# A change to a kernel

A Trainium2 kernel in raw Bass. Each change is traced through the code before it is run; then its result is given, and at the end why.

## The inputs

From the reference program:

~~~python
D_MODEL = 1024
BATCH = 1
SEQ = 512
DEPTH = 1
CHUNK = 128
SGU_HEADS = 8
SGU_HEAD_DIM = D_MODEL // SGU_HEADS
SGU_WIDTH = SGU_HEADS * SGU_HEAD_DIM
POOL_WINDOWS = (2, 4, 8, 16)
POOL_GROUPS = len(POOL_WINDOWS)
POOL_WIDTH = D_MODEL
POOL_GROUP_DIM = POOL_WIDTH // POOL_GROUPS
N_BRANCHES = 2
SPLIT_SGU = 2 * SGU_WIDTH
SPLIT_POOL = SPLIT_SGU + POOL_WIDTH
IN_WIDTH = SPLIT_POOL + N_BRANCHES * D_MODEL
N_EXPERTS = 16
N_EXPERT_GROUPS = 4
EXPERTS_PER_GROUP = N_EXPERTS // N_EXPERT_GROUPS
TOP_K = 2
D_EXPERT = D_MODEL // 2
N_MOD = 6
EPS = 1e-6
kernel_name = 'hybrid_sgu_pool_grouped_moe_adaln'
_drawn_inputs = setup_inputs
def setup_inputs(seed: int = 0) -> dict:
    key = jax.random.key(seed)
    ks = jax.random.split(key, 24)
    f32 = jnp.float32
    nrm = lambda k, shape, s: jax.random.normal(k, shape, f32) * s
    L, D = DEPTH, D_MODEL
    return {
        'x': nrm(ks[0], (BATCH, SEQ, D), 1.0),
        'c': nrm(ks[1], (BATCH, D), 1.0),
        'w_ada': nrm(ks[2], (L, D, N_MOD * D), 0.5 * D ** -0.5),
        'b_ada': nrm(ks[3], (L, N_MOD * D), 0.02),
        'norm_mix_g': 1.0 + nrm(ks[4], (L, D), 0.02),
        'w_in': nrm(ks[5], (L, D, IN_WIDTH), D ** -0.5),
        'v_norm_g': 1.0 + nrm(ks[6], (L, SGU_WIDTH), 0.02),
        'sgu_w': nrm(ks[7], (L, SGU_HEADS, CHUNK, CHUNK), CHUNK ** -0.5),
        'sgu_b': 1.0 + nrm(ks[8], (L, SGU_HEADS, CHUNK), 0.1),
        'pool_w': nrm(ks[9], (L, POOL_GROUPS, POOL_GROUP_DIM, POOL_GROUP_DIM), POOL_GROUP_DIM ** -0.5),
        'pool_scale': 1.0 + nrm(ks[10], (L, POOL_WIDTH), 0.1),
        'w_branch_a': nrm(ks[11], (L, SGU_WIDTH, D), SGU_WIDTH ** -0.5),
        'w_branch_b': nrm(ks[12], (L, POOL_WIDTH, D), POOL_WIDTH ** -0.5),
        'w_out': nrm(ks[13], (L, D, D), D ** -0.5),
        'norm_ffn_g': 1.0 + nrm(ks[14], (L, D), 0.02),
        'router_w': nrm(ks[15], (D, N_EXPERTS), D ** -0.5),
        'router_bias': nrm(ks[16], (N_EXPERTS,), 0.01),
        'w_exp_gate': nrm(ks[17], (L, N_EXPERTS, D, D_EXPERT), D ** -0.5),
        'w_exp_up': nrm(ks[18], (L, N_EXPERTS, D, D_EXPERT), D ** -0.5),
        'w_exp_down': nrm(ks[19], (L, N_EXPERTS, D_EXPERT, D), D_EXPERT ** -0.5),
        'final_norm_g': 1.0 + nrm(ks[20], (D,), 0.02),
    }
def setup_inputs(seed=0):
    import zlib
    import numpy as np
    out = dict(_drawn_inputs(seed))
    spreads = {}
    factors = {'norm_mix_g': 6.159,
     'v_norm_g': 17.753,
     'final_norm_g': 8.116,
     'norm_ffn_g': 8.0,
     'router_bias': 4.248}
    for name, (base, spread) in spreads.items():
        noise = np.random.default_rng([zlib.crc32(name.encode()), seed]).standard_normal(out[name].shape)
        drawn = base * np.exp(spread * noise) if base else spread * noise
        out[name] = jnp.asarray(drawn.astype(out[name].dtype))
    for name, factor in factors.items():
        out[name] = (out[name] * factor).astype(out[name].dtype)
    return out
~~~

## The kernel

This version passes the check below. Parts that the changes do not touch are left out, as marked.

~~~python
from contextlib import ExitStack
import concourse.bass as bass
from concourse import mybir
F32 = mybir.dt.float32
F32R = mybir.dt.float32r
I32 = mybir.dt.int32
ALU = mybir.AluOpType
ACT = mybir.ActivationFunctionType
AX_X = mybir.AxisListType.X
ds = bass.ds
P = 128
SEQ = 512
NT = SEQ // P
D = 1024
ND = D // P
NH = 8
E = 16
# ... lines 18 to 22 left out
CH = 2048
CC = CH // ND
RING_A = 4
RING = 6
V0, U0, P0, G0, O0 = 0, 4, 8, 12, 28
M0 = 32
# ... lines 29 to 35 left out
TILES_MAX = E + 8
LAST_BANK = 2
SKIP = 2048
LEAST = 1.1754943508222875e-38
FIN_X = (4, 5, 6, 8)
def tokens_moe_kernel(nc, A, out):
# ... lines 42 to 56 left out
    with ctx:
        def sb(name, shape, dt=F32):
            return ctx.enter_context(nc.sbuf_tensor(name, shape, dt))
        def sem(name):
            return ctx.enter_context(nc.semaphore(name))
        ps = ctx.enter_context(nc.psum_tensor("ps", [P, 8, 512], F32))
        ident = sb("ident", [P, P])
        ones = sb("ones", [P, P])
        before = sb("before", [P, P])
        signal = sb("signal", [1, RING, E])
        raw = sb("raw", [P, RING, CH])
        wsplit = sb("wsplit", [P, RING, 2, CH], F32R)
        with nc.sbuf_tensor("hT", [P, 2, ND, SEQ], F32R) as hT:
            pass
        hgT = sb("hgT", [P, 2, ND, P], F32R)
        aT = sb("aT", [P, 2, NF, P], F32R)
        aT_last = hgT[:, :, 0:NF, :]
        with nc.sbuf_tensor("below_tail", [P, 3 * D], F32), nc.sbuf_tensor("tail_sel", [P, 2, SEQ], F32R) as tail_sel:
            pass
        with nc.sbuf_tensor("below_sel", [P, 3 * D], F32), nc.sbuf_tensor("sel", [P, NT, P], F32R) as sel:
# ... lines 77 to 82 stand in the diff
        ones_r = sb("ones_r", [P, P], F32R)
        r_mask = sb("r_mask", [P, (NT + 1) * E], F32R)
        router = sb("router", [P, ND, E])
        cols = sb("cols", [P, 48])
        c_silu = sb("c_silu", [P, ND])
        mod_cols = sb("mod_cols", [P, 16])
        gain = sb("gain", [P, ND])
# ... lines 90 to 97 left out
        pos1 = sb("pos1", [P, NT, E])
        info = sb("info", [P, NT, E, 4], F32R)
        base = sb("base", [P, TILES_MAX])
        expert_of = sb("expert_of", [P, 32], I32)
        weights_of = sb("weights_of", [P, 2, TILES_MAX], I32)
        row_w = sb("row_w", [P, TILES_MAX])
        row_dest = sb("row_dest", [P, TILES_MAX], I32)
        tok_idx = sb("tok_idx", [P, 1], I32)
# ... lines 106 to 115 left out
        hf = raw[:, 4:6, :].rearrange("p s (t d) -> p (s t) d", d=D)
# ... lines 117 to 136 left out
        rows_in = sem("rows_in")
        x_in = [sem(f"x_in{t}") for t in range(NT)]
        wnat_in, bsb_in, router_in, bb_in = map(sem, ("wnat_in", "bsb_in", "router_in", "bb_in"))
        bias_in, wpool_in, gff_in, x_again = map(sem, ("bias_in", "wpool_in", "gff_in", "x_again"))
        landed = [sem(f"landed{s}") for s in range(RING)]
        hi_ready, lo_ready, chunk_used, ada_used, ada_step = map(
            sem, ("hi_ready", "lo_ready", "chunk_used", "ada_used", "ada_step"))
        consts, pool_step, causal, cols_t, cols_ready, c_ready = map(
            sem, ("consts", "pool_step", "causal", "cols_t", "cols_ready", "c_ready"))
        maccb_zero, rms_ready, xT_saved = map(sem, ("maccb_zero", "rms_ready", "xT_saved"))
        ws_t, ws_ready, squares, xhat_ready, xT_t, mod_mm, mod_ready, gain_ready = map(
            sem, ("ws_t", "ws_ready", "squares", "xhat_ready", "xT_t", "mod_mm", "mod_ready", "gain_ready"))
        h_aff, h_hi, h_lo = map(sem, ("h_aff", "h_hi", "h_lo"))
        chain, rooted = sem("chain"), sem("rooted")
        v_gelu, v_centred, v_square, v_ready, u_ready = map(
            sem, ("v_gelu", "v_centred", "v_square", "v_ready", "u_ready"))
        s_mm, ya_f, ya_hi, ya_lo = map(sem, ("s_mm", "ya_f", "ya_hi", "ya_lo"))
        z_ready, pooled_ready, mix_mm, yb_hi, yb_lo = map(
            sem, ("z_ready", "pooled_ready", "mix_mm", "yb_hi", "yb_lo"))
        gate_ready, merge_a, merge_t, merge_b, m_hi, m_lo = map(
            sem, ("gate_ready", "merge_a", "merge_t", "merge_b", "m_hi", "m_lo"))
        row_mm, row_ready, o_tile, x2_half = map(sem, ("row_mm", "row_ready", "o_tile", "x2_half"))
# ... lines 159 to 164 stand in the diff
            sem, ("silu_ready", "a_ready", "a_trans", "aT_hi", "aT_lo", "y_ready", "dest_ready", "scattered"))
        gfin_in, fin_x, fin_sq, fin_gain, fin_rms_ready, fin_ready, fin_scaled, out_done = map(
            sem, ("gfin_in", "fin_x", "fin_sq", "fin_gain", "fin_rms_ready", "fin_ready", "fin_scaled", "out_done"))
        y_zero, zero_row, hg_zero, tail_sel_ready, tail_hi, tail_lo, tail_mm = map(
            sem, ("y_zero", "zero_row", "hg_zero", "tail_sel_ready", "tail_hi", "tail_lo", "tail_mm"))
        y_in = [sem(f"y_in{t}") for t in range(NT)]
# ... lines 171 to 186 left out
        r_d3, r_p3, r_sel3, r_m3 = map(te_view, (r_d, r_p, r_sel, r_m))
        r_4, r_4b, r_4c = (small(NT) for _ in range(3))
# ... lines 189 to 194 left out
        sub_ready = sem("sub_ready")
        def mix_hi(act, activation, i):
            for j in range(2):
                m = 2 * (3 - i) + j
                act.wait_ge(mix_mm, 2 * i + j + 1)
                activation(yb[:, 0, m, :], ps[:, 2 * i + j, :], ACT.Copy,
                           scale=cols[:, 24 + m:25 + m]).then_inc(yb_hi, 1)
        def mix_lo(dve, V, i):
            for j in range(2):
                m = 2 * (3 - i) + j
                dve.wait_ge(yb_hi, 2 * i + j + 1)
# ... lines 206 to 211 stand in the diff
                if t >= 2:
                    act.wait_ge(logits_mm, t - 1)
                activation(hfT[:, t % 2, 4 * half:4 * half + 4, :].rearrange("p k m -> p (k m)"),
                           ps[:, 5 * (t % 2) + half, :], ACT.Copy).then_inc(hfT_ready, 1)
        block = ctx.enter_context(nc.Block())
        def split_slot(n):
            if n == M0 - 1:
# ... lines 219 to 221 left out
            return n % 2 if n < M0 else (n - M0 + 2) % RING
        def raw_place(n):
            if n < U0:
                r = V_PLACE[n]
            else:
                r = RAW_V + n if n < G0 else (RAW_O + n - O0 if n >= O0 else None)
            return r % RING_A, 16 * (r // RING_A + 1)
        def wait_reg(engine, semaphore, value, least=1):
            if not isinstance(value, int):
                value = engine.to_reg(value)
            engine.wait_ge(semaphore, least)
            engine.wait_ge(semaphore, value)
        @block.sync
        def _(sp):
# ... lines 236 to 261 left out
            sp.wait_ge(lo_ready, 1)
# ... lines 263 to 267 left out
            sp.wait_ge(lo_ready, 2)
            load_v(3)
            sp.wait_ge(zero_row, 1)
            for t in range(NT):
                sp.dma_start(y_pairs[t].rearrange("p (a n) -> p a n", n=D),
                             wsT.unsqueeze(1).broadcast_to([P, 2, D])).then_inc(y_zero, 16)
            sp.dma_start(wnat.rearrange("p (h j) -> p h j", h=NH),
                         A["sgu_w"][0].rearrange("h i j -> i h j")).then_inc(wnat_in, 16)
            for n in range(U0, G0):
                if n < U0 + 2:
                    sp.wait_ge(ada_used, n - U0 + 7)
                else:
                    sp.wait_ge(lo_ready, n - RING_A + 1)
# ... lines 281 to 288 left out
            with sp.Fori(0, 4) as q:
                for j, (w, c0) in enumerate(((w_in, 3 * D), (w_a, 0), (w_in, 4 * D), (w_b, 0))):
                    wait_reg(sp, lo_ready, q * 4 + (P0 + 1 + j))
                    wait_reg(sp, ada_used, q * 4 + (5 + j))
                    load(j, w[:, :, ds(q * CC + c0, CC)], ND)
                for j in range(4):
                    wait_reg(sp, lo_ready, q * 4 + (G0 + 1 + j))
                    load(j, w_ada[:, :, ds(q * (4 * CC) + (2 * D + j * CC), CC)], ND)
# ... lines 297 to 300 left out
            sp.wait_ge(m_lo, ND)
            sp.dma_start(mx[:, :].rearrange("p (t d) -> p t d", t=NT), x_rows).then_inc(x_again, 16)
            sp.wait_ge(lo_ready, O0 + 1)
            sp.dma_start(gff, A["norm_ffn_g"][0].partition_broadcast(P)).then_inc(gff_in, 16)
            for c in range(2):
                sp.wait_ge(lo_ready, M0 - 1 + c)
                load(c + 2, w_gate[0, :, 4 * c:4 * c + 4, :], 4)
            load(1, w_gate[1, :, 4:8, :], 4)
            for c in range(2):
                sp.wait_ge(lo_ready, M0 + 1 + c)
                load(c + 2, w_up[1, :, 4 * c:4 * c + 4, :], 4)
            for t in range(NT):
                sp.wait_ge(hf_ready, t + 1)
# ... lines 314 to 319 stand in the diff
            for c in range(2):
                sp.wait_ge(lo_ready, M0 + 3 + c)
                load(c + 4, w_down[0, :, 2 * c:2 * c + 2, :], 2)
            def part(i, table, chunks, source):
                new = sp.value_load(weights_of[0:1, 0, ds(table, 1)], min_val=0, max_val=1)
                again = sp.value_load(weights_of[0:1, 1, ds(table, 1)], min_val=0, max_val=1)
                with sp.If(new > 0):
                    for c in chunks:
                        wait_reg(sp, lo_ready, i * 6 + (25 + c))
                        src, k = source(c)
                        load(c, src.rearrange("a p k f -> (a p) k f"), k)
                with sp.If(again > 0):
                    for c in chunks:
                        wait_reg(sp, lo_ready, i * 6 + (25 + c))
                        sp.dma_start(signal[:, c, :], A["router_bias"]).then_inc(landed[c], 16)
            sp.wait_ge(tiles_ready, 1)
            tiles = sp.value_load(expert_of[0:1, 31:32], min_val=0, max_val=7) + E
            with sp.Fori(2, tiles) as i:
# ... lines 338 to 343 left out
            for c in range(2):
                wait_reg(sp, lo_ready, tiles * 6 + (25 + c))
# ... lines 346 to 352 left out
        def _(pool):
# ... lines 354 to 362 left out
            g.iota(tok_i[:, :], pattern=[[P, NT]], base=0, channel_multiplier=1).then_inc(pool_step, 1)
# ... lines 364 to 368 left out
            g.affine_select(out=beats[:, :, :], in_=beats[:, :, :], compare_op=ALU.is_ge, fill=0.0, base=0,
                            pattern=[[-1, EG], [1, EG]], channel_multiplier=0).then_inc(pool_step, 1)
            pool.wait_ge(pool_step, 2)
            g.affine_select(out=beats[:, :, :], in_=beats[:, :, :], compare_op=ALU.is_ge, fill=LEAST, base=0,
                            pattern=[[1, EG], [-1, EG]], channel_multiplier=0)
            g.tensor_copy(iota1[:, :], iota_i[:, :])
# ... lines 375 to 377 left out
            g.affine_select(out=w_ihj, in_=w_ihj, compare_op=ALU.is_ge, fill=0.0, base=0,
                            pattern=[[0, NH], [-1, P]], channel_multiplier=1).then_inc(causal, 1)
            for h in range(NH):
                pool.wait_ge(ya_hi, h + 1)
                g.tensor_tensor(ya[:, 1, h, :], u[:, h, :], ya[:, 0, h, :].bitcast(F32),
                                ALU.subtract).then_inc(ya_lo, 1)
            pool.wait_ge(mix_mm, NH)
            g.memset(macc_b, 0.0).then_inc(maccb_zero, 1)
            pool.wait_ge(maccb_zero, 1)
# ... lines 387 to 393 stand in the diff
            def scatter(j):
                wait_reg(pool, y_ready, j + 1)
                wait_reg(pool, dest_ready, j + 1)
# ... lines 397 to 399 left out
            for c in range(2):
                pool.wait_ge(hi_ready, M0 + c + 1)
                pool.wait_ge(lo_ready, M0 + c)
                g.tensor_tensor(wsplit[:, c + 2, 1, :], raw[:, c + 2, :], wsplit[:, c + 2, 0, :].bitcast(F32),
                                ALU.subtract).then_inc(lo_ready, 1)
            pool.wait_ge(row_ready, 4)
            for t in range(NT - 1):
                pool.wait_ge(hf_scaled, t + 1)
                g.tensor_tensor(hf[:, t, :], hf[:, t, :], shf, ALU.add).then_inc(hf_ready, 1)
            pool.wait_ge(hf_saved, 16 * NT)
# ... lines 410 to 416 stand in the diff
            pool.wait_ge(tiles_ready, 1)
            tiles = pool.value_load(expert_of[0:1, 31:32], min_val=0, max_val=7) + E
# ... lines 419 to 425 stand in the diff
            for t in range(NT):
                pool.wait_ge(y_in[t], 16)
                pool.dma_start(x_tiles[:, t, :], y_pairs[t][:, D:2 * D], accum_op=ALU.add).then_inc(y_in[t], 16)
# ... lines 429 to 433 left out
        def _(act):
            A_ = nc.scalar.activation
            def hi(n, slot, count, used=None):
                act.wait_ge(landed[slot], count)
                if used is not None:
                    act.wait_ge(chunk_used, used)
                A_(wsplit[:, n, 0, :], raw[:, slot, :], ACT.Copy).then_inc(hi_ready, 1)
            def square_root(col, n):
                A_(root[:, 0:n], stats[:, col:col + n], ACT.Sqrt, bias=eps_col[:, 0:1],
# ... lines 443 to 446 left out
            A_(c_silu[:, :], cols[:, 0:ND], ACT.Silu).then_inc(c_ready, 1)
            act.wait_ge(consts, 1)
            root_table(0)
            for t in range(NT):
# ... lines 451 to 453 left out
                A_(raw[:, 5, 0:D], x_tiles[:, t, :], ACT.Square, accum_out=stats[:, t:t + 1]).then_inc(squares, 1)
# ... lines 455 to 457 left out
            for t in range(NT):
                A_(x_tiles[:, t, :], x_tiles[:, t, :], ACT.Copy, scale=stats[:, t:t + 1]).then_inc(xhat_ready, 1)
            act.wait_ge(xT_t, NT)
            for b in range(2):
                A_(xT_late[:, 2 * b:2 * b + 2, :], ps[:, 2 * b:2 * b + 2, :], ACT.Copy).then_inc(xT_saved, 1)
            hi(split_slot(0), *raw_place(0))
            def h_affine(k):
                act.wait_ge(gain_ready, k // 4 + 1)
                x_k = ps[:, 4 + k, :] if k < 4 else xT_late[:, k - 4, :]
                A_(x_k, x_k, ACT.Identity, scale=gain[:, k:k + 1], bias=mod_cols[:, k:k + 1]).then_inc(h_aff, 1)
            def h_high(k):
                x_k = ps[:, 4 + k, :] if k < 4 else xT_late[:, k - 4, :]
                act.wait_ge(h_aff, k + 1)
                A_(hT[:, 0, k, :], x_k, ACT.Copy).then_inc(h_hi, 1)
# ... lines 472 to 484 left out
            for n in range(V0, G0):
# ... lines 486 to 488 left out
                if n < U0 and n % 2:
                    act.wait_ge(chunk_used, n + 1)
# ... lines 491 to 501 left out
                if n == U0 + 1:
                    act.wait_ge(ws_t, 1)
                    act.wait_ge(y_zero, 16 * NT)
                    A_(wsT, ps[:, 6:8, :].rearrange("p b n -> p (b n)"), ACT.Copy).then_inc(ws_ready, 1)
                    act.wait_ge(ws_ready, 1)
                    act.dma_start(bsb, A["sgu_b"][0].rearrange("h i -> (h i)").partition_broadcast(P)).then_inc(bsb_in, 16)
                if U0 <= n < P0:
                    act.wait_ge(chunk_used, n + 1)
                    for m in range(2 * (n - U0), 2 * (n - U0) + 2):
                        if m == 0:
                            act.wait_ge(xT_t, NT)
                        A_(u[:, m, :], ps[:, m, :], ACT.Gelu_apprx_tanh).then_inc(u_ready, 1)
                if n == P0:
                    for h in range(NH):
# ... lines 516 to 518 left out
                        A_(ya[:, 0, h, :], u[:, h, :], ACT.Copy).then_inc(ya_hi, 1)
                if n > P0 + 1:
                    mix_hi(act, A_, n - P0 - 2)
                if n >= P0:
                    i = n - P0
                    act.wait_ge(chunk_used, n + 1)
                    act.wait_ge(ya_lo, NH)
                    act.wait_ge(s_mm, NH)
                    for j in range(2):
                        if i:
                            act.wait_ge(pooled_ready, 2 * i + j - 1)
                        A_(z[j][:, 16:], ps[:, 2 * i + j, :], ACT.Copy).then_inc(z_ready, 1)
            mix_hi(act, A_, 2)
            mix_hi(act, A_, 3)
            with act.Fori(0, 4) as q:
                def hi_next(j):
                    act.wait_ge(landed[(j + 1) % 4], (q * 2 + (RAW_G // 4 + 1 + (2 if j == 3 else 0))) * 16)
                    act.wait_ge(chunk_used, q * 4 + (G0 + j))
                    A_(wsplit[:, (j + 1) % 2, 0, :], raw[:, (j + 1) % 4, :], ACT.Copy).then_inc(hi_ready, 1)
                hi_next(0)
                act.wait_ge(chunk_used, q * 4 + (G0 + 1))
                for b in range(2):
                    A_(sig_a[:, b, :], ps[:, b, :], ACT.Sigmoid).then_inc(gate_ready, 1)
                hi_next(1)
                hi_next(2)
                act.wait_ge(chunk_used, q * 4 + (G0 + 3))
                for b in range(2):
                    A_(sig_b[:, b, :], ps[:, 4 + b, :], ACT.Sigmoid).then_inc(gate_ready, 1)
                hi_next(3)
            act.wait_ge(chunk_used, G0 + 15)
            for k in range(ND):
                act.wait_ge(merge_b, k + 1)
                A_(hT[:, 0, k, :], merged[:, k, :], ACT.Copy).then_inc(m_hi, 1)
            root_table(1)
            for n in range(O0 + 1, O0 + 4):
# ... lines 554 to 559 stand in the diff
                    turned(act, A_, 1)
                act.wait_ge(x2_half, 2 * t + 2)
                A_(hf[:, t, :], x_tiles[:, t, :], ACT.Square, accum_out=stats[:, 24 + t:25 + t]).then_inc(sq2, 1)
# ... lines 563 to 570 stand in the diff
                hi(c + 4, c + 4, 16, M0)
            def rows_hi(j):
                act.wait_ge(hg_t, j + 1)
                A_(hgT[:, 0, :, :].rearrange("p k m -> p (k m)"), ps[:, 2:4, :].rearrange("p b n -> p (b n)"),
                   ACT.Copy).then_inc(hg_hi, 1)
            def silu(i, gate_used):
                act.wait_ge(chunk_used, gate_used)
                act.wait_ge(a_ready, i)
                A_(act_g, ps[:, 0, :], ACT.Silu).then_inc(silu_ready, 1)
            def a_hi(i):
                act.wait_ge(a_trans, i + 1)
                A_(aT[:, 0, :, :].rearrange("p k m -> p (k m)"), ps[:, 4, :], ACT.Copy).then_inc(aT_hi, 1)
            def tile(i, gate_used):
                def hi_c(c):
                    act.wait_ge(landed[c], (i + (2, 2, 3, 3, 2, 2)[c] + (13 if c < 4 else 0)) * 16)
                    act.wait_ge(chunk_used, i * 6 + (31 + c))
                    A_(wsplit[:, c, 0, :], raw[:, c, :], ACT.Copy).then_inc(hi_ready, 1)
                hi_c(0)
                hi_c(1)
                silu(i, gate_used)
                hi_c(2)
                hi_c(3)
                rows_hi(i + 1)
# ... lines 594 to 600 stand in the diff
            tiles = act.value_load(expert_of[0:1, 31:32], min_val=0, max_val=7) + E
            with act.Fori(2, tiles - 1) as i:
                tile(i, i * 6 + 32)
            def last_hi(c):
                act.wait_ge(landed[c], tiles * 16 + 14 * 16)
                act.wait_ge(chunk_used, tiles * 6 + (25 + c))
                A_(wsplit[:, c, 0, :], raw[:, c, :], ACT.Copy).then_inc(hi_ready, 1)
            last_hi(0)
            silu(tiles - 1, tiles * 6 + 26)
            last_hi(1)
            act.wait_ge(a_trans, tiles)
            A_(aT_last[:, 0, :, :].rearrange("p k m -> p (k m)"), ps[:, 4, :], ACT.Copy).then_inc(aT_hi, 1)
            root_table(2)
            act.wait_ge(y_ready, tiles - 1)
            act.wait_ge(chunk_used, tiles * 6 + 28)
            A_(y_hi[0].rearrange("p (b n) -> p b n", b=2), ps[:, 5:7, :], ACT.Copy).then_inc(tail_hi, 1)
            for half in range(2):
                act.wait_ge(y_ready, tiles + half)
                A_(y_hi[1][:, half * 512:half * 512 + 512], ps[:, LAST_BANK + half, :], ACT.Copy).then_inc(tail_hi, 1)
# ... lines 620 to 635 left out
        def _(dve):
            V = nc.vector
            steps = [0]
            def step(ins):
                steps[0] += 1
                ins.then_inc(chain, 1)
            def done():
                dve.wait_ge(chain, steps[0])
            def lo(n, slot):
                V.tensor_tensor(wsplit[:, n, 1, :], raw[:, slot, :], wsplit[:, n, 0, :].bitcast(F32),
                                ALU.subtract).then_inc(lo_ready, 1)
            def lo_n(n, slot):
                dve.wait_ge(hi_ready, n + 1)
                lo(split_slot(n), slot)
# ... lines 650 to 688 left out
            def ada(acc, slot, a):
                for k in range(ND):
                    ins = V.scalar_tensor_tensor(out=acc, in0=raw[:, slot, k * CC:(k + 1) * CC],
# ... lines 692 to 703 left out
            def ada_head(i):
# ... lines 705 to 709 left out
                for k in range(4):
                    w_k, c_k = raw[:, r % RING_A, k * 512:(k + 1) * 512], c_silu[:, 4 * (i % 2) + k:4 * (i % 2) + k + 1]
                    if k == 0 and i % 2 == 0:
                        ins = V.tensor_scalar(acc, w_k, c_k, None, ALU.mult)
                    else:
                        ins = V.scalar_tensor_tensor(out=acc, in0=w_k, scalar=c_k, in1=acc, op0=ALU.mult, op1=ALU.add)
# ... lines 716 to 752 left out
            for n in range(V0, G0):
# ... lines 754 to 784 left out
                if n >= P0:
# ... lines 786 to 789 left out
                    for j in range(2):
                        dve.wait_ge(z_ready, 2 * i + j + 1)
                        src, d, turn = z[j], 1, 0
                        while d < w:
# ... lines 794 to 798 left out
                            src, d, turn = dst, 2 * d, 1 - turn
# ... lines 800 to 815 left out
            def merged_lo(k):
                dve.wait_ge(m_hi, k + 1)
                V.tensor_tensor(hT[:, 1, k, :], merged[:, k, :], hT[:, 0, k, :].bitcast(F32),
                                ALU.subtract).then_inc(m_lo, 1)
            def gate_round(q, last=False):
# ... lines 821 to 829 left out
                dve.wait_ge(chunk_used, q * 4 + (G0 + 2))
# ... lines 831 to 842 left out
                dve.wait_ge(chunk_used, q * 4 + (G0 + 4))
# ... lines 844 to 856 left out
            dve.wait_ge(lo_ready, O0 + 1)
# ... lines 858 to 863 left out
            for b in range(4):
                dve.wait_ge(row_mm, b + 5)
                c = slice((b % 2) * 512, (b % 2) * 512 + 512)
                if b < 2:
                    ins = V.scalar_tensor_tensor(out=gff[:, c], in0=ps[:, b, :], scalar=1.0, in1=gff[:, c],
                                                 op0=ALU.add, op1=ALU.mult)
                else:
                    ins = V.tensor_copy(gf[:, c], ps[:, b, :])
                ins.then_inc(row_ready, 1)
# ... lines 873 to 881 left out
            def normed(t):
                dve.wait_ge(sq2, t + 1)
                root_inverse_1(t)
                V.scalar_tensor_tensor(out=hf[:, t, :], in0=x_tiles[:, t, :], scalar=stats[:, 24 + t:25 + t],
                                       in1=gff, op0=ALU.mult, op1=ALU.mult).then_inc(hf_scaled, 1)
            lo_n(O0 + 3, 3)
            def mixed(t, half):
                if t < NT - 1:
                    dve.wait_ge(o_tile, 2 * t + half + 1)
                else:
                    dve.wait_ge(chunk_used, M0 - 1 + half)
# ... lines 893 to 899 left out
                if t < NT - 1:
                    mixed(t + 1, 0)
                normed(t)
# ... lines 903 to 908 stand in the diff
                                 ALU.add))
            step(V.memset(r_m_all[:, NT * E:], 0.0))
            step(V.tensor_copy(before_r[:, :], before[:, :]))
# ... lines 912 to 915 left out
            te = [P, NT, E]
            dve.wait_ge(logits_mm, NT)
            step(V.tensor_reduce(r_4, lg, AX_X, ALU.max))
            done()
            V.tensor_tensor(r_d3, lg, r_4.unsqueeze(2).broadcast_to(te), ALU.subtract).then_inc(sub_ready, 1)
            dve.wait_ge(expd, 1)
            step(V.tensor_reduce(r_4, r_p3, AX_X, ALU.add))
            done()
            step(V.reciprocal(r_4, r_4))
            done()
            step(V.tensor_tensor(r_p3, r_p3, r_4.unsqueeze(2).broadcast_to(te), ALU.mult))
# ... lines 927 to 930 left out
            def rank(values, n, result):
# ... lines 932 to 939 left out
                step(V.tensor_reduce(result, r_ge[:, 0:n], AX_X, ALU.add))
# ... lines 941 to 948 left out
            step(V.tensor_reduce(r_gs, r_m.rearrange("p (g e) -> p g e", e=EG), AX_X, ALU.add))
            done()
            rank(r_gs.rearrange("p (t g) -> p t g", t=NT), NT, r_gr.rearrange("p (t g) -> p t g", t=NT))
            V.scalar_tensor_tensor(out=r_mask[:, 0:NT * E].rearrange("p (g e) -> p g e", e=EG),
                                   in0=r_gr.unsqueeze(2).broadcast_to(ge3), scalar=1.0, in1=top_g, op0=ALU.is_lt,
                                   op1=ALU.mult).then_inc(mask_ready, 1)
            dve.wait_ge(mask_ready, 1)
            r_on = r_mask[:, 0:NT * E].bitcast(F32)
            r_on3 = te_view(r_on)
# ... lines 958 to 992 stand in the diff
                V.tensor_tensor(hgT[:, 1, :, :].rearrange("p k m -> p (k m)"),
# ... lines 994 to 1006 stand in the diff
            step(V.tensor_tensor(r_x2, r_x, r_x3, ALU.add))
            done()
            step(V.tensor_scalar(r_extra, r_x2[:, 0:1], -1.0 - E, None, ALU.add))
            done()
            step(V.memset(r_x2[:, 0:1], 1.0))
            done()
# ... lines 1013 to 1019 stand in the diff
            step(V.tensor_reduce(r_n, r_le, AX_X, ALU.add))
# ... lines 1021 to 1028 stand in the diff
            step(V.tensor_tensor(r_extra, r_extra, r_cum[:, E - 1:E], ALU.add))
            done()
            step(V.tensor_tensor(r_i, r_i, r_wrap, ALU.add))
            step(V.scalar_tensor_tensor(out=r_n, in0=r_wrap, scalar=-float(E), in1=r_n, op0=ALU.mult, op1=ALU.add))
            done()
            step(V.tensor_tensor(r_i, r_i, r_first, ALU.subtract))
            step(V.tensor_copy(expert_of[:, 0:TILES_MAX], r_n))
            step(V.tensor_tensor(weights_of[:, 1, 1:TILES_MAX], r_n[:, 1:TILES_MAX], r_n[:, 0:TILES_MAX - 1],
                                 ALU.is_equal))
            step(V.tensor_tensor(weights_of[:, 0, 1:TILES_MAX], r_n[:, 1:TILES_MAX], r_n[:, 0:TILES_MAX - 1],
                                 ALU.not_equal))
            done()
# ... lines 1041 to 1047 stand in the diff
                dve.wait_ge(a_trans, i)
                V.tensor_tensor(a_t, ps[:, 1, :], act_g, ALU.mult).then_inc(a_ready, 1)
            def a_lo(i):
                dve.wait_ge(aT_hi, i + 1)
                V.tensor_tensor(aT[:, 1, :, :].rearrange("p k m -> p (k m)"), ps[:, 4, :],
                                aT[:, 0, :, :].rearrange("p k m -> p (k m)").bitcast(F32),
                                ALU.subtract).then_inc(aT_lo, 1)
            def destination(j):
                dve.wait_ge(idx_ready, j + 1)
                dve.wait_ge(scattered, j * 16)
                V.tensor_copy(dest_now[:, :], row_dest[:, ds(j, 1)]).then_inc(dest_ready, 1)
            def results(j, used):
                dve.wait_ge(chunk_used, used)
                dve.wait_ge(idx_ready, j + 1)
                dve.wait_ge(scattered, j * 16)
                V.scalar_tensor_tensor(out=y, in0=ps[:, 5:7, :].rearrange("p b n -> p (b n)"),
                                       scalar=row_w[:, ds(j, 1)], in1=gf, op0=ALU.mult,
# ... lines 1065 to 1088 left out
            tiles = dve.value_load(expert_of[0:1, 31:32], min_val=0, max_val=7) + E
# ... lines 1090 to 1095 left out
            dve.wait_ge(idx_mm, tiles + 1)
            for j in range(2):
                for t in range(NT):
                    ins = V.tensor_scalar(tail_sel[:, j, t * P:(t + 1) * P], iota1[:, :], float(t * P - 1),
                                          tail_tok[:, j:j + 1], ALU.add, ALU.is_equal)
            ins.then_inc(tail_sel_ready, 1)
            dve.wait_ge(hi_ready, tiles * 6 + 31)
            lo(0, 0)
            hidden(tiles - 1, tiles * 6 + 28)
            dve.wait_ge(hi_ready, tiles * 6 + 32)
            lo(1, 1)
            dve.wait_ge(aT_hi, tiles)
            V.tensor_tensor(aT_last[:, 1, :, :].rearrange("p k m -> p (k m)"), ps[:, 4, :],
                            aT_last[:, 0, :, :].rearrange("p k m -> p (k m)").bitcast(F32),
                            ALU.subtract).then_inc(aT_lo, 1)
            dve.wait_ge(chunk_used, tiles * 6 + 30)
# ... lines 1112 to 1115 left out
            V.tensor_tensor(y_lo[0], y_53, y_hi[0].bitcast(F32), ALU.subtract).then_inc(tail_lo, 1)
            for half in range(2):
                c = slice(half * 512, half * 512 + 512)
                dve.wait_ge(chunk_used, tiles * 6 + (31 + half))
# ... lines 1120 to 1123 left out
                V.tensor_tensor(y_lo[1][:, c], ps[:, LAST_BANK + half, :], y_hi[1][:, c].bitcast(F32),
                                ALU.subtract).then_inc(tail_lo, 1)
# ... lines 1126 to 1154 left out
        def _(pe):
            def three(out, w_hi, w_lo, m_hi_, m_lo_, first, last):
                nc.tensor.matmul(out, w_hi, m_hi_, start=first, stop=False)
                nc.tensor.matmul(out, w_hi, m_lo_, start=False, stop=False)
                return nc.tensor.matmul(out, w_lo, m_hi_, start=False, stop=last)
# ... lines 1160 to 1179 left out
            def wblock(s, part, k, width):
                return wsplit[:, s, part, k * width:(k + 1) * width]
            def v_chunk(n, tokens, used):
                s, half, kh = split_slot(n), n % 2, n // 2
                pe.wait_ge(lo_ready, n + 1)
                for t in tokens:
                    for k in range(4):
                        kk = 4 * kh + k
# ... lines 1188 to 1194 left out
            def by_feature(s, moving, bank):
                for m in range(2):
                    for k in range(ND):
                        col = k * CC + m * P
# ... lines 1199 to 1234 left out
            def mix(i):
# ... lines 1236 to 1238 left out
                for dj in range(2):
                    for k in range(2):
                        col = (2 * g + k) * 256 + dj * P
# ... lines 1242 to 1244 left out
            for n in range(P0, G0):
                pe.wait_ge(lo_ready, n + 1)
# ... lines 1247 to 1253 left out
            with pe.Fori(0, 4) as q:
                for j in range(4):
                    pe.wait_ge(lo_ready, q * 4 + (G0 + j + 1))
# ... lines 1257 to 1261 left out
            def out_tile(n, t):
                s, half, kh = split_slot(n), (n - O0) % 2, (n - O0) // 2
                for k in range(4):
                    kk = 4 * kh + k
# ... lines 1266 to 1269 left out
            pe.wait_ge(merge_a, ND)
            for b in range(4):
                row(b, b)
            pe.wait_ge(lo_ready, O0 + 1)
            pe.wait_ge(m_lo, 4)
            pe.wait_ge(merge_b, ND)
# ... lines 1276 to 1281 left out
            mm.then_inc(chunk_used, 1)
            pe.wait_ge(lo_ready, O0 + 2)
# ... lines 1284 to 1286 left out
            mm.then_inc(chunk_used, 1)
            pe.wait_ge(lo_ready, O0 + 3)
            pe.wait_ge(m_lo, ND)
            for t in range(NT):
                mm = out_tile(O0 + 2, t)
                mm.then_inc(o_tile if t < NT - 1 else chunk_used, 1)
                if t == 0:
                    pe.wait_ge(lo_ready, O0 + 4)
                mm = out_tile(O0 + 3, t)
                mm.then_inc(o_tile if t < NT - 1 else chunk_used, 1)
# ... lines 1297 to 1304 left out
            def turn_normed(t):
                pe.wait_ge(hf_ready, t + 1)
# ... lines 1307 to 1310 left out
                for k in range(ND):
                    mm = nc.tensor.transpose(ps[:, 5 * (t % 2) + k // 4, (k % 4) * P:(k % 4 + 1) * P],
                                             hf[:, t, k * P:(k + 1) * P], ident[:, :])
# ... lines 1314 to 1322 left out
            pe.wait_ge(mask_ready, 1)
            nc.tensor.matmul(ps[:, 2, 0:(NT + 1) * E], before_r[:, :], r_mask[:, :], start=True, stop=False)
            for t in range(1, NT + 1):
                mm = nc.tensor.matmul(ps[:, 2, t * E:(NT + 1) * E], ones_r[:, :], r_mask[:, 0:(NT + 1 - t) * E],
# ... lines 1327 to 1341 stand in the diff
                                             hg[:, k * P:(k + 1) * P], ident[:, :])
                mm.then_inc(hg_t, 1)
            def gate_up(i, first_chunk, slot0):
                pe.wait_ge(hg_lo, i + 1)
                for c in range(4):
                    pe.wait_ge(lo_ready, first_chunk + (c + 1))
                    for k in range(4):
                        kk = 4 * (c % 2) + k
                        mm = three(ps[:, c // 2, :], hgT[:, 0, kk, :], hgT[:, 1, kk, :],
                                   wblock(slot0 + c, 0, k, 512), wblock(slot0 + c, 1, k, 512), kk == 0, kk == ND - 1)
                    mm.then_inc(chunk_used, 1)
            def down(i, first_chunk, slot0=4, bank=5, between=None):
# ... lines 1354 to 1356 left out
                for c in range(2):
                    pe.wait_ge(lo_ready, first_chunk + (c + 1))
                    for k in range(2):
                        for half in range(2):
                            w = 2 * k + half
                            mm = three(ps[:, bank + half, :], aT[:, 0, 2 * c + k, :], aT[:, 1, 2 * c + k, :],
                                       wblock(slot0 + c, 0, w, 512), wblock(slot0 + c, 1, w, 512),
                                       c == 0 and k == 0, c == 1 and k == 1)
                    mm.then_inc(chunk_used, 1)
                    if c == 0 and between:
                        between()
            def turn_hidden(i):
                pe.wait_ge(a_ready, i + 1)
                pe.wait_ge(aT_lo, i)
                for k in range(NF):
                    mm = nc.tensor.transpose(ps[:, 4, k * P:(k + 1) * P], a_t[:, k * P:(k + 1) * P], ident[:, :])
# ... lines 1373 to 1382 stand in the diff
            turn_hidden(0)
            def tile(i, e2):
                gate_up(i, i * 6 + 30, 0)
                index(i + 2, e2)
                turn(i + 1)
# ... lines 1388 to 1390 left out
            tiles = pe.value_load(expert_of[0:1, 31:32], min_val=0, max_val=7) + E
            with pe.Fori(2, tiles - 1) as i:
                tile(i, expert_ahead(i))
            gate_up(tiles - 1, tiles * 6 + 24, 0)
            down(tiles - 2, tiles * 6 + 28, between=lambda: turn_hidden(tiles - 1))
            pe.wait_ge(aT_lo, tiles)
            pe.wait_ge(lo_ready, tiles * 6 + 32)
            for half in range(2):
# ... lines 1399 to 1403 left out
                mm.then_inc(chunk_used, 1)
# ... lines 1405 to 1412 left out
            pe.wait_ge(idx_ready, tiles + 1)
# ... lines 1414 to 1439 left out
~~~

## The check

Each version is built for the chip and then run in the instruction-level simulator with its race detector on. The run must end, and the outputs must be finite and agree with the reference within bounds. A version can fail by a data race, a semaphore race, a deadlock, NaN or inf, wrong values, a read of memory that it has not written, or a refusal by the build. The simulator fills memory that was never written with NaN and refuses most reads of bytes that still belong to an earlier tile.

## Change 1, to the kernel above

~~~diff
--- before.py
+++ after.py
@@ -77,6 +77,8 @@
             pass
         work = sb("work", [P, 5 * D])
         mx = sb("mx", [P, NT * D])
+        with nc.sbuf_tensor("sel_first", [P, NT, P], F32R) as sel_first:
+            pass
         tmp = sb("tmp", [P, 2 * D])
         iota1 = sb("iota1", [P, P])
         before_r = sb("before_r", [P, P], F32R)
@@ -159,6 +161,8 @@
         sq2, hf_scaled, hf_ready, hf_saved, hf_t, hfT_ready, logits_mm, expd, mask_ready, pos_mm, tiles_ready = map(
             sem, ("sq2", "hf_scaled", "hf_ready", "hf_saved", "hf_t", "hfT_ready", "logits_mm", "expd", "mask_ready",
                   "pos_mm", "tiles_ready"))
+        hs_hi, hs_lo, row0_mm, row0_hi, row0_lo, info_ready = map(
+            sem, ("hs_hi", "hs_lo", "row0_mm", "row0_hi", "row0_lo", "info_ready"))
         sel_ready, idx_mm, idx_ready, gathered, hg_t, hg_hi, hg_lo = map(
             sem, ("sel_ready", "idx_mm", "idx_ready", "gathered", "hg_t", "hg_hi", "hg_lo"))
         silu_ready, a_ready, a_trans, aT_hi, aT_lo, y_ready, dest_ready, scattered = map(
@@ -206,6 +210,8 @@
                 V.scalar_tensor_tensor(out=yb[:, 1, m, :], in0=ps[:, 2 * i + j, :], scalar=cols[:, 24 + m:25 + m],
                                        in1=yb[:, 0, m, :].bitcast(F32), op0=ALU.mult,
                                        op1=ALU.subtract).then_inc(yb_lo, 1)
+        def hf_part(t, part):
+            return wsplit[:, 1 - t // 2, part, (t % 2) * D:(t % 2 + 1) * D]
         def turned(act, activation, t):
             for half in range(2):
                 act.wait_ge(hf_t, 2 * t + half + 1)
@@ -314,6 +320,7 @@
                 sp.dma_start(hf_out[:, t, :], hf[:, t, :]).then_inc(hf_saved, 16)
             sp.wait_ge(hf_saved, 16 * NT)
             sp.wait_ge(hf_t, 2 * NT)
+            sp.wait_ge(hs_lo, NT)
             for c in range(2):
                 load(c + 4, w_up[0, :, 4 * c:4 * c + 4, :], 4)
             load(0, w_gate[1, :, 0:4, :], 4)
@@ -387,7 +394,8 @@
             pool.dma_start(macc_b[0:1, :], A["b_ada"][:, 2 * D:6 * D]).then_inc(bb_in, 16)
             def gather(j):
                 wait_reg(pool, idx_ready, j + 1)
-                wait_reg(pool, hg_t, j, 0)
+                if not isinstance(j, int) or j > 1:
+                    wait_reg(pool, hg_t, j)
                 g.indirect_dma_start(out=hg, out_offset=None, in_=hf_dram,
                                      in_offset=bass.IndirectOffsetOnAxis(ap=tok_idx[:, 0:1], axis=0),
                                      bounds_check=SEQ - 1, oob_is_err=False).then_inc(gathered, 16)
@@ -410,7 +418,7 @@
             pool.wait_ge(logits_mm, NT)
             g.memset(hg, 0.0).then_inc(hg_zero, 1)
             pool.wait_ge(hg_zero, 1)
-            for j in range(4):
+            for j in range(1, 4):
                 gather(j)
             pool.wait_ge(y_zero, 16 * NT)
             scatter(0)
@@ -419,7 +427,7 @@
             with pool.Fori(2, tiles - 1) as i:
                 gather(i + 2)
                 scatter(i - 1)
-            wait_reg(pool, gathered, tiles * 16 + 16)
+            wait_reg(pool, gathered, tiles * 16)
             wait_reg(pool, scattered, tiles * 16 - 32)
             for t in range(NT):
                 pool.dma_start(x_tiles[:, t, :], y_pairs[t][:, 0:D], accum_op=ALU.add).then_inc(y_in[t], 16)
@@ -554,6 +562,10 @@
                 hi(split_slot(n), *raw_place(n), min(n - 1, O0 + 1))
             for c in range(2):
                 hi(c + 2, c + 2, 16 * (RAW_O // 4 + 2), G0 + 16)
+            def rows_split(t):
+                act.wait_ge(hf_ready, t + 1)
+                act.wait_ge(chunk_used, O0 + 2 if t < 2 else M0 - 1)
+                A_(hf_part(t, 0), hf[:, t, :], ACT.Copy).then_inc(hs_hi, 1)
             for t in range(NT):
                 if t == NT - 1:
                     turned(act, A_, 0)
@@ -563,8 +575,11 @@
                 act.wait_ge(sq2, t + 1)
                 A_(root[:, t:t + 1], stats[:, 24 + t:25 + t], ACT.Sqrt, bias=eps_col[:, 0:1],
                    scale=1.0 / D).then_inc(rooted, 1)
-            for t in range(2, NT):
-                turned(act, A_, t)
+                if t:
+                    rows_split(t - 1)
+            turned(act, A_, 2)
+            rows_split(NT - 1)
+            turned(act, A_, 3)
             act.wait_ge(sub_ready, 1)
             A_(r_p, r_d, ACT.Exp).then_inc(expd, 1)
             for c in range(2):
@@ -594,7 +609,11 @@
                 hi_c(4)
                 hi_c(5)
                 a_hi(i)
-            rows_hi(0)
+            for half in range(2):
+                act.wait_ge(row0_mm, 2 * half + 1)
+                A_(hgT[:, 0, 4 * half:4 * half + 4, :].rearrange("p k m -> p (k m)"), ps[:, 2 + half, :],
+                   ACT.Copy).then_inc(hg_hi if half else row0_hi, 1)
+            act.wait_ge(hg_t, 1)
             tile(0, M0 + 2)
             tile(1, 6 + 32)
             act.wait_ge(tiles_ready, 1)
@@ -903,6 +922,10 @@
             dve.wait_ge(hf_scaled, NT)
             dve.wait_ge(hf_ready, NT - 1)
             V.tensor_tensor(hf[:, NT - 1, :], hf[:, NT - 1, :], shf, ALU.add).then_inc(hf_ready, 1)
+            for t in range(NT):
+                dve.wait_ge(hs_hi, t + 1)
+                V.tensor_tensor(hf_part(t, 1), hf[:, t, :], hf_part(t, 0).bitcast(F32),
+                                ALU.subtract).then_inc(hs_lo, 1)
             dve.wait_ge(consts, 2)
             step(V.tensor_scalar(r_4c, tok_f[:, :], 2.0, float(-SKIP), ALU.mult, ALU.add))
             step(V.tensor_scalar(info[:, :, :, 0], tok_f[:, :].unsqueeze(2).broadcast_to([P, NT, E]), float(-SKIP), None,
@@ -958,35 +981,43 @@
             step(V.tensor_tensor(r_p, r_p, r_on, ALU.mult))
             step(V.tensor_tensor(r_d3, r_on3, iota1[:, 0:E].unsqueeze(1).broadcast_to(te), ALU.mult))
             done()
-            step(V.tensor_reduce(r_4, r_p3, AX_X, ALU.add))
-            step(V.tensor_reduce(r_4b, r_d3, AX_X, ALU.max))
-            done()
-            step(V.reciprocal(r_4, r_4))
-            step(V.tensor_tensor(r_d3, r_d3, r_4b.unsqueeze(2).broadcast_to(te), ALU.is_equal))
-            done()
-            step(V.tensor_tensor(r_p3, r_p3, r_4.unsqueeze(2).broadcast_to(te), ALU.mult))
-            step(V.tensor_tensor(info[:, :, :, 3], r_d3, r_4c.unsqueeze(2).broadcast_to(te), ALU.add))
-            done()
-            step(V.tensor_copy(info[:, :, :, 1], r_p3))
-            done()
-            step(V.tensor_tensor(info[:, :, :, 2], r_p3, info[:, :, :, 1].bitcast(F32), ALU.subtract))
             dve.wait_ge(pos_mm, 1)
             step(V.scalar_tensor_tensor(out=pos1[:, :, :], in0=ps[:, 2, 0:NT * E].rearrange("p (t e) -> p t e", t=NT),
                                         scalar=1.0, in1=r_on3, op0=ALU.add, op1=ALU.mult))
             step(V.tensor_copy(r_cnt, ps[:, 2, NT * E:NT * E + E]))
             done()
+            for t in range(NT):
+                ins = V.tensor_scalar(sel_first[:, t, :], iota1[:, :], base[:, 0:1], pos1[:, t, 0:1],
+                                      ALU.add, ALU.is_equal)
+            ins.then_inc(sel_ready, 1)
+            step(V.tensor_reduce(r_4, r_p3, AX_X, ALU.add))
+            step(V.tensor_reduce(r_4b, r_d3, AX_X, ALU.max))
+            done()
+            step(V.reciprocal(r_4, r_4))
+            step(V.tensor_tensor(r_d3, r_d3, r_4b.unsqueeze(2).broadcast_to(te), ALU.is_equal))
+            done()
+            step(V.tensor_tensor(r_p3, r_p3, r_4.unsqueeze(2).broadcast_to(te), ALU.mult))
+            step(V.tensor_tensor(info[:, :, :, 3], r_d3, r_4c.unsqueeze(2).broadcast_to(te), ALU.add))
+            done()
+            step(V.tensor_copy(info[:, :, :, 1], r_p3))
+            done()
+            V.tensor_tensor(info[:, :, :, 2], r_p3, info[:, :, :, 1].bitcast(F32),
+                            ALU.subtract).then_inc(info_ready, 1)
             def select(j, e):
-                dve.wait_ge(idx_mm, j)
+                if not isinstance(j, int) or j > 1:
+                    dve.wait_ge(idx_mm, j)
                 for t in range(NT):
                     ins = V.tensor_scalar(sel[:, t, :], iota1[:, :], base[:, ds(j, 1)], pos1[:, t, ds(e, 1)],
                                           ALU.add, ALU.is_equal)
                 ins.then_inc(sel_ready, 1)
             def indices(j):
-                dve.wait_ge(idx_mm, j + 1)
-                dve.wait_ge(gathered, j * 16)
-                V.tensor_scalar(tok_idx[:, :], ps[:, 7, 0:1], float(SKIP), None, ALU.add)
-                V.tensor_reduce(row_w[:, ds(j, 1)], ps[:, 7, 1:3], AX_X, ALU.add)
-                V.tensor_scalar(row_dest[:, ds(j, 1)], ps[:, 7, 3:4], float(SKIP), None,
+                dve.wait_ge(idx_mm, 2 if isinstance(j, int) and j == 0 else j + 1)
+                col = 4 if isinstance(j, int) and j == 1 else 0
+                if not isinstance(j, int) or j > 1:
+                    dve.wait_ge(gathered, j * 16 - 16)
+                V.tensor_scalar(tok_idx[:, :], ps[:, 7, col:col + 1], float(SKIP), None, ALU.add)
+                V.tensor_reduce(row_w[:, ds(j, 1)], ps[:, 7, col + 1:col + 3], AX_X, ALU.add)
+                V.tensor_scalar(row_dest[:, ds(j, 1)], ps[:, 7, col + 3:col + 4], float(SKIP), None,
                                 ALU.add).then_inc(idx_ready, 1)
             def rows_lo(j):
                 dve.wait_ge(hg_hi, j + 1)
@@ -994,13 +1025,18 @@
                                 ps[:, 2:4, :].rearrange("p b n -> p (b n)"),
                                 hgT[:, 0, :, :].rearrange("p k m -> p (k m)").bitcast(F32),
                                 ALU.subtract).then_inc(hg_lo, 1)
-            select(0, 0)
+            def first_rows_lo(half):
+                dve.wait_ge(hg_t if half else row0_mm, 1 if half else 2)
+                V.tensor_copy(hgT[:, 1, 4 * half:4 * half + 4, :].rearrange("p k m -> p (k m)"),
+                              ps[:, 5 + half, :]).then_inc(hg_lo if half else row0_lo, 1)
+            select(1, 1)
+            first_rows_lo(0)
+            lo_n(M0 + 2, 4)
+            first_rows_lo(1)
             step(V.tensor_scalar(r_x, r_cnt, float(P), None, ALU.is_gt))
             step(V.tensor_scalar(r_x2, r_cnt, float(2 * P), None, ALU.is_gt))
             step(V.tensor_scalar(r_x3, r_cnt, float(3 * P), None, ALU.is_gt))
             done()
-            indices(0)
-            select(1, 1)
             step(V.tensor_tensor(r_x, r_x, r_x2, ALU.add))
             step(V.tensor_scalar(r_x3, r_x3, 1.0, None, ALU.add))
             done()
@@ -1013,7 +1049,6 @@
             step(V.tensor_tensor_scan(r_cum, ones[:, 0:E], r_x2, 0.0, ALU.mult, ALU.add))
             done()
             ie = [P, TILES_MAX, E]
-            lo_n(M0 + 2, 4)
             step(V.tensor_tensor(r_le, iota1[:, 0:TILES_MAX].unsqueeze(2).broadcast_to(ie),
                                  r_cum.unsqueeze(1).broadcast_to(ie), ALU.is_gt))
             done()
@@ -1021,8 +1056,9 @@
             done()
             step(V.tensor_tensor(r_le, r_le, r_cum.unsqueeze(1).broadcast_to(ie), ALU.mult))
             done()
+            indices(0)
             indices(1)
-            rows_lo(0)
+            lo_n(M0 + 3, 5)
             step(V.tensor_reduce(r_first, r_le, AX_X, ALU.max))
             step(V.tensor_scalar(r_wrap, r_n, float(E), None, ALU.is_ge))
             step(V.tensor_scalar(r_i, iota1[:, 0:TILES_MAX], -1.0, None, ALU.add))
@@ -1041,7 +1077,6 @@
             step(V.tensor_scalar(base[:, 2:TILES_MAX], r_i[:, 2:TILES_MAX], float(P), None, ALU.mult))
             V.tensor_copy(expert_of[:, 31:32], r_extra).then_inc(tiles_ready, 1)
             dve.wait_ge(tiles_ready, 1)
-            lo_n(M0 + 3, 5)
             def hidden(i, up_used):
                 dve.wait_ge(silu_ready, i + 1)
                 dve.wait_ge(chunk_used, up_used)
@@ -1327,15 +1362,20 @@
                                       start=False, stop=(t == NT))
             mm.then_inc(pos_mm, 1)
             def index(j, e):
+                first = isinstance(j, int) and j == 0
+                col = 4 if isinstance(j, int) and j == 1 else 0
                 pe.wait_ge(sel_ready, j + 1)
-                pe.wait_ge(idx_ready, j)
+                if not isinstance(j, int) or j > 1:
+                    pe.wait_ge(idx_ready, j)
+                else:
+                    pe.wait_ge(info_ready, 1)
                 for t in range(NT):
-                    mm = nc.tensor.matmul(ps[:, 7, 0:4], sel[:, t, :],
+                    mm = nc.tensor.matmul(ps[:, 7, col:col + 4], (sel_first if first else sel)[:, t, :],
                                           info[:, t, ds(e, 1), :].rearrange("p a n -> p (a n)"),
                                           start=(t == 0), stop=(t == NT - 1))
                 mm.then_inc(idx_mm, 1)
             def turn(j):
-                pe.wait_ge(gathered, j * 16 + 16)
+                pe.wait_ge(gathered, j * 16)
                 pe.wait_ge(hg_lo, j)
                 for k in range(ND):
                     mm = nc.tensor.transpose(ps[:, 2 + k // 4, (k % 4) * P:(k % 4 + 1) * P],
@@ -1373,10 +1413,31 @@
                 mm.then_inc(a_trans, 1)
             def expert_ahead(i):
                 return pe.value_load(expert_of[0:1, ds(i + 2, 1)], min_val=0, max_val=E - 1)
-            index(0, 0)
-            index(1, 1)
-            turn(0)
-            gate_up(0, M0, 2)
+            def first_rows(half):
+                for part in range(2):
+                    for k in range(4 * half, 4 * half + 4):
+                        for t in range(NT):
+                            mm = nc.tensor.matmul(ps[:, (2, 5)[part] + half, (k % 4) * P:(k % 4 + 1) * P],
+                                                  hf_part(t, part)[:, k * P:(k + 1) * P], sel_first[:, t, :],
+                                                  start=(t == 0), stop=(t == NT - 1))
+                    mm.then_inc(hg_t if half and part else row0_mm, 1)
+            pe.wait_ge(sel_ready, 1)
+            pe.wait_ge(hs_lo, NT)
+            first_rows(0)
+            first_rows(1)
+            for c in range(4):
+                half = c % 2
+                pe.wait_ge(hg_hi if half else row0_hi, 1)
+                pe.wait_ge(hg_lo if half else row0_lo, 1)
+                pe.wait_ge(lo_ready, M0 + c + 1)
+                for k in range(4):
+                    kk = 4 * half + k
+                    mm = three(ps[:, c // 2, :], hgT[:, 0, kk, :], hgT[:, 1, kk, :],
+                               wblock(2 + c, 0, k, 512), wblock(2 + c, 1, k, 512), kk == 0, kk == ND - 1)
+                mm.then_inc(chunk_used, 1)
+                if c == 0:
+                    index(0, 0)
+                    index(1, 1)
             pe.wait_ge(tiles_ready, 1)
             index(2, expert_ahead(0))
             turn(1)
~~~

### Trace

1. Hunks in order.
 - `sel_first` (2048 B) is allocated after `mx` and freed, so `tmp` covers it.
 - Six new semaphores; `hf_part` maps hf rows into `wsplit` slots 1 and 0.
 - SP waits `hs_lo` before refilling raw 4 and 5.
 - Pool drops gather 0, and its final `gathered` count becomes `tiles * 16`.
 - ACT adds `rows_split`, two half copies into `hgT`, and a wait on `hg_t`.
 - DVE adds the `hs_lo` loop, moves the info steps, builds `sel_first`, and edits `select`, `indices` and the `lo_n` places.
 - PE edits `index` and `turn`, and replaces turn(0) with `first_rows` on banks 2, 3, 5, 6, with indices 0 and 1 after chunk 0.

2. `wsplit` slots 1 and 0 as row storage. `hf_part(0)` and `hf_part(1)` lie in slot 1, `hf_part(2)` and `hf_part(3)` in slot 0, 1024 floats each, filling CH = 2048. By `n % 2`, chunk 29 was in slot 1 and chunk 30 in slot 0. `O0 + 2` = 30 says chunk 29 is used; `M0 - 1` = 31 says chunk 30 is used. Is chunk 31 in slot 1? The body of its special case is left out, but its high half waits only `min(30, 29)` = 29, before chunk 29 is used, so slot 1 would already have been unsafe. The later fill of slots 4 and 5 waits M0 = 32. The new waits fit.

3. Who overwrites those rows? `hi_c(0)` of tile 0 waits only `chunk_used` 31, which does not cover `first_rows`. The added `act.wait_ge(hg_t, 1)` precedes `tile(0, M0 + 2)`, and the first `hg_t` increment is on the last matmul of `first_rows(1)`. The Trainium skill's tensor-engine page says matmuls complete in program order, so all reads are finished. DVE's low halves follow ACT's `hi_ready`. Closed.

4. The raw side. `hf` is raw 4 and 5. DVE's `hs_lo` t waits `hs_hi` t+1, so `hs_lo` = 4 implies both readers are done, and SP loads slots 4 and 5 only then. The `hf_saved` and `hf_t` waits remain. Closed.

5. Can `rows_split` block ACT in a cycle? At t = 1, ACT does Square(1) and Sqrt(1), then waits `hf_ready` 1. That needs `normed(0)`, which needs `sq2` 1 and root 0, both already issued. At t = 2 it needs `hf_ready` 2, from `normed(1)`, whose `sq2` 2 has been given. At t = 3, `turned(0)` and `turned(1)` still come first; then `rows_split(2)` needs `hf_ready` 3 and count 31, reached when the last tile of chunk 30 finishes. `rows_split(3)` needs `hf_ready` 4, which DVE gives before its `hs_hi` loop. No cycle is found.

6. `sel_first` is written after `pos1` and `r_cnt` are closed by `done()`, from `iota1`, `base[:, 0:1]` and `pos1`. The printed rewrite of `base` starts at column 2; columns 0 and 1 were already read by the old `select(0, 0)` and `select(1, 1)`, so their fill is earlier, in a line left out. `sel_ready` goes to 1, then `select(1, 1)` gives 2; `index(j)` waits j + 1. Other names inside `tmp` are in lines left out. One printed writer later than this, that of `act_g`, waits `chunk_used` 34, after PE's index(0). Whether `r_le` or `hg` lies over these 2048 bytes cannot be read here; it remains a risk without a finding.

7. Banks of `first_rows`. Bank 2 held the positions; DVE read them before `sel_ready`. Logits were consumed by DVE before `mask_ready`, which PE has waited for. Banks 5 and 6 held turned tile 3; ACT signals `hfT_ready` after the copy, and the `logits_mm` count NT that DVE awaited implies PE consumed it. Each 128-column group finishes before the next start on that bank, so clearing bits over the bank, as the skill's PSUM page describes, hurts no open sum.

8. Counts: part 0 half 0 gives `row0_mm` 1, part 1 half 0 gives 2, part 0 half 1 gives 3, and part 1 half 1 gives `hg_t` 1. ACT waits 1 and 3 and reads banks 2 and 3. DVE waits 2, then `hg_t` 1, and reads 5 and 6. No reader shares a bank with PE's current write. Chunk 0 waits `row0_hi` and `row0_lo`, chunk 1 waits `hg_hi` and `hg_lo`. `turn(1)`, which rewrites banks 2 and 3, follows both on PE.

9. Values. Stationary is `hf_part` [token, feature], moving is `sel_first` [token, slot], so the output is [feature, slot], the layout of `hgT`. Each column takes one row or none; a 1 times an F32R value keeps the high and low parts. Empty slots are 0. The operands are F32R on both sides, outputs are PSUM, and the DVE copies have one PSUM input. Legal.

10. The index path. index(0) writes bank 7 columns 0:4, index(1) columns 4:8; group 0 is closed by then. `info_ready` follows the last info write, and columns 0, 1 and 3 are closed by earlier `done()` calls. Could DVE read bank 7 while index(1) writes it? `indices(0)` waits `idx_mm` 2, so no. index(2) waits `idx_ready` 2.

11. `indices(0)` and `indices(1)` both write `tok_idx` with no gather between. Gather 0 is gone, and gather(1) waits `idx_ready` 2, so it sees the second value. The pair is a write after write on one in-order engine, and nothing reads between. The skill's vector page warns of read after write only; ACT's repeated Square into `raw[:, 5, 0:D]` has the same printed form. The weights and destinations go to separate columns.

12. Gather counts. gather(1) makes 16; `turn(1)` waits 16; `indices(2)` waits 2*16-16 = 16; gather(2) waits `hg_t` 2, which is turn(1). In the loop, gather(i+2) reaches index `tiles`, so 3 + (tiles - 3) = tiles gathers, and the last wait is `tiles * 16`. `hg` was zeroed before gather(1), so rows it skips are finite. Any other use of `gathered` would be in lines left out.

13. Deadlock around chunk order. DVE: select(1), first low half (`row0_mm` 2), `lo_n(M0+2)` (needs `hi_ready` 35, issued by ACT before its half copies), second low half, steps, `indices(0)` (needs index(1) on PE, after chunk 0, which needs `lo_ready` 33 from Pool), `indices(1)`, `lo_n(M0+3)`. PE chunk 2 needs 35 and chunk 3 needs 36; neither sits before index(1). ACT's silu(0) needs 34, given by chunk 1. Then `tiles_ready` follows on DVE. Pool's two `lo_ready` increments precede its `hf_ready`, which DVE awaited, so 35 and 36 cannot overtake them. Closed.

14. Weighing. No printed line gives a fault. The riskiest printed access is tile 0's refill of `wsplit` slots 0 and 1 under PE's row reads, closed by `act.wait_ge(hg_t, 1)`. The remaining doubt is what else lives in `tmp`. The forecast is a pass.

Verdict before the run: it passes the check (chance of passing: 77 in 100).

### Result

The version failed with a data race.

~~~text
RaceCondition: Single-core race (core 0)
WRITE(tok_idx) without proper synchronization with prior op WRITE(tok_idx) which is DVE instruction #445, but this WRITE is only synchronized with DVE instructions through #444.
Prior Instruction I-2017 : DVE TensorScalarPtr wait:S[idx_mm]>=2 out=[dt.int32@tok_idx_set:[[1, 128], [1, 1]]] in=[dt.float32@ps_set+3584:[[4096, 128], [1, 1]], 2048] op0=AluOpType.add reverse0=False op1=AluOpType.bypass reverse1=False apply_transpose=False is_tensor_scalar_addr=False is_scalar_tensor_tensor=False is_tensor_tensor_scan=False negate_second_output=False 
Current Instruction I-2021 : DVE TensorScalarPtr wait:S[idx_mm]>=2 out=[dt.int32@tok_idx_set:[[1, 128], [1, 1]]] in=[dt.float32@ps_set+3588:[[4096, 128], [1, 1]], 2048] op0=AluOpType.add reverse0=False op1=AluOpType.bypass reverse1=False apply_transpose=False is_tensor_scalar_addr=False is_scalar_tensor_tensor=False is_tensor_tensor_scan=False negate_second_output=False 
~~~

## Trying a fix

The message names two DVE writes of `tok_idx`, I-2017 and I-2021. Both carry `idx_mm` >= 2, reading bank 7 at columns 0 and 4: they are `indices(0)` and `indices(1)`. Only DVE instructions through #444 are known finished before I-2021; the earlier write is #445. Previously `indices(1)` waited `gathered` 16; gather 0 waited `idx_ready` 1, which follows the first write. The change removed gather 0 and that wait for `j` up to 1, and put the two calls together. Step 11 saw the pair, but wrongly let engine order cover it. The repair must order the writes or remove one. A wait on `idx_ready` 1 would do, but nothing now reads index 0, so omitting it matches the change. `row_w` and `row_dest` use separate columns; later index writes keep their `gathered` waits.

~~~diff
--- before.py
+++ after.py
@@ -1016,5 +1016,6 @@
                 if not isinstance(j, int) or j > 1:
                     dve.wait_ge(gathered, j * 16 - 16)
-                V.tensor_scalar(tok_idx[:, :], ps[:, 7, col:col + 1], float(SKIP), None, ALU.add)
+                if not isinstance(j, int) or j > 0:
+                    V.tensor_scalar(tok_idx[:, :], ps[:, 7, col:col + 1], float(SKIP), None, ALU.add)
                 V.tensor_reduce(row_w[:, ds(j, 1)], ps[:, 7, col + 1:col + 3], AX_X, ALU.add)
                 V.tensor_scalar(row_dest[:, ds(j, 1)], ps[:, 7, col + 3:col + 4], float(SKIP), None,
~~~

The first `tok_idx` write becomes that of `indices(1)`, which gather 1 reads after `idx_ready` 2; `indices(2)` then waits `gathered` 16. `indices(0)` still writes its weight and destination and gives `idx_ready` 1, so no count or space total changes. The wait on `idx_mm` 2 moves to the weight reduction. The remaining risk is a fault hidden so far, chiefly reuse of the bytes of `sel_first` in `tmp` or a left-out count. A pass is likely. Chance of passing: 80 in 100.

The patched version passed the check.

The run confirms that removing the first write clears the race and that the simulator meets no other fault; it was not run on a chip. The patch cures the fault: after it, `indices(1)` is the first to write `tok_idx`. It adds no wait and gives up no overlap and no part of the change. The alternative, a wait on `idx_ready` 1, was not run.

## Why change 1 failed

The rule comes from the check: a second write of the same bytes on the Vector engine needs a wait or an explicit drain that covers the first. Before the change, the `done()` calls between the two index calls ordered them as well as gather 0. Harm on a chip is not settled: the Trainium skill's vector page measures stale same-engine reads, cured by one intervening DVE op. That measurement is of reads, not of two writes, and two instructions stand between these writes.

The trace in hindsight. Step 11 went wrong. It found the exact pair, "`indices(0)` and `indices(1)` both write `tok_idx` with no gather between", then closed it by "a write after write on one in-order engine" and by likeness to ACT's repeated Square. Neither is a rule. That the vector page warns of read after write is no permission for two writes, and the likeness rests on a case whose surrounding lines are partly left out.

The printed code pointed the other way. `step` and `done` make DVE wait on its own `chain` count between dependent operations, so the kernel does not treat queue order as completion. Listing what the removed `dve.wait_ge(gathered, j * 16)` had ordered for `j` = 1, and what now stands between the two calls, would have left the second write with only PE's `idx_mm`. The same list would have shown that index 0 had lost its reader, and so that its write could go, as in the patched version.

Step 12 recounted `gathered` correctly for the gathers that remain, but not what the dropped wait had protected. Step 14 carried the error on: "No printed line gives a fault" is false, and the access at fault was the pair in step 11, not the refill of `wsplit`.

To carry over. When a change removes a consumer and the wait on it, check whether that wait also ordered two writes of the consumer's buffer on one engine; under this race detector, issue order on the Vector engine did not order such a pair.
